# A change to a kernel

A Trainium2 kernel in raw Bass. Each change is traced through the code before it is run; then its result is given, and at the end why.

## The inputs

From the reference program:

~~~python
D_MODEL = 1024
BATCH = 1
SEQ = 512
DEPTH = 1
CTX_LEN = 256
GRID_W = 64
N_MIXERS = 3
ALPHA = (2 * DEPTH) ** 0.25
BETA = (8 * DEPTH) ** -0.25
LN_EPS = 1e-6
RMS_EPS = 1e-6
N_MOD = 6
FFN_HIDDEN = -(-8 * D_MODEL // (3 * 256)) * 256
POOL_WINDOWS = (2, 4, 8, 16)
N_POOL_GROUPS = len(POOL_WINDOWS)
POOL_GROUP_DIM = D_MODEL // N_POOL_GROUPS
HGRN_HEAD_DIM = 128
HGRN_HEADS = D_MODEL // HGRN_HEAD_DIM
HGRN_CHUNK = 64
NA_HEAD_DIM = 64
NA_HEADS = D_MODEL // NA_HEAD_DIM
NA_ROWS = 8
NA_COLS = 16
NA_QBLOCK = 16
NA_KBAND = 32
N_POOL_LAYERS = len(range(0, DEPTH, N_MIXERS))
N_HGRN_LAYERS = len(range(1, DEPTH, N_MIXERS))
N_NA_LAYERS = len(range(2, DEPTH, N_MIXERS))
DEPTH_2 = 2
N_MIXERS_2 = 2
N_MLA_LAYERS = (DEPTH_2 + 1) // N_MIXERS_2
N_HYENA_LAYERS = DEPTH_2 // N_MIXERS_2
MLA_HEADS = 8
QK_NOPE_DIM = 128
QK_ROPE_DIM = 64
V_HEAD_DIM = 128
Q_LORA_RANK = 384
KV_LORA_RANK = 256
MLA_IN_DIM = Q_LORA_RANK + KV_LORA_RANK + QK_ROPE_DIM
ROPE_THETA = 10000.0
def setup_inputs(seed=0):
    out = dict(first_inputs(seed))
    for name, value in second_inputs(seed + 1).items():
        if name != "x":
            out[name + "_2"] = value
    return out
def setup_inputs(seed=0):
    import zlib
    import numpy as np
    out = dict(_drawn_inputs(seed))
    spreads = {}
    factors = {'pool_scale': 8.0,
     'mla_g_q_2': 8.0,
     'mla_g_kv_2': 8.0,
     'hy_freq_2': 3.381,
     'ln2_g_2': 2.762,
     'hy_d_bias_2': 2.853,
     'ln2_b_2': 5.025}
    for name, (base, spread) in spreads.items():
        noise = np.random.default_rng([zlib.crc32(name.encode()), seed]).standard_normal(out[name].shape)
        drawn = base * np.exp(spread * noise) if base else spread * noise
        out[name] = __import__('jax').numpy.asarray(drawn.astype(out[name].dtype))
    for name, factor in factors.items():
        out[name] = (out[name] * factor).astype(out[name].dtype)
    return out
~~~

## The kernel

This version passes the check below. Parts that the changes do not touch are left out, as marked.

~~~python
import math
from contextlib import ExitStack, contextmanager
import numpy as np
import concourse.bass as bass
from concourse import mybir
F32 = mybir.dt.float32
F32R = mybir.dt.float32r
I32 = mybir.dt.int32
ACT = mybir.ActivationFunctionType
ALU = mybir.AluOpType
AX_X = mybir.AxisListType.X
P = 128
T = 512
D = 1024
KD = D // P
# ... lines 16 to 23 left out
HALF = T // 2
# ... lines 25 to 55 left out
class Val:
    def __init__(self, const, step=0):
        self.const, self.step = const, step
    def __add__(self, n):
        return Val(self.const + n, self.step)
    def __mul__(self, n):
        return Val(self.const * n, self.step * n)
    def half(self):
        assert self.step % 2 == 0
        return Val(self.const // 2, self.step // 2)
    def of(self, loop_index):
        return self.const if not self.step else loop_index * self.step + self.const
class Token:
    def __init__(self, count, val):
        self.count, self.val = count, val
    def before(self):
        assert self.val.step
        return Token(self.count, self.val + -self.val.step)
class Count:
    def __init__(self, handle):
        self.handle, self.val = handle, Val(0)
    def did(self, instruction, by=1):
        instruction.then_inc(self.handle, by)
        self.val = self.val + by
        return Token(self, self.val)
class Program:
# ... lines 82 to 90 left out
    def sb(self, ctx, name, shape, dt=F32):
        return ctx.enter_context(self.nc.sbuf_tensor(name, shape, dt))
    def wait(self, engine, *tokens):
        for t in tokens:
            if t is not None:
                engine.wait_ge(t.count.handle, t.val.of(self.index))
# ... lines 97 to 108 left out
def build_program(nc, a, out):
    ctx = ExitStack()
    with ctx:
        p = Program(nc, ctx)
        PE, SC, VE, GP, SP = nc.tensor, nc.scalar, nc.vector, nc.gpsimd, nc.sync
        pe, act, dve, pool, used = p.pe, p.act, p.dve, p.pool, p.used
        wait = p.wait
        X = p.sb(ctx, "x_residual", [P, KD, T])
        AH = p.sb(ctx, "act_hi", [P, KD, T], F32R)
        AL = p.sb(ctx, "act_lo", [P, KD, T], F32R)
# ... lines 119 to 124 left out
        AFF = p.sb(ctx, "affine", [P, 7, 2, KD])
        ident = p.sb(ctx, "identity", [P, P])
# ... lines 127 to 131 left out
        ps = ctx.enter_context(nc.psum_tensor("ps", [P, 8, 512], F32))
        def par(name, k=0):
            at, n = PARAMS[name]
            assert k < n
            return PV[:, at + k:at + k + 1]
# ... lines 137 to 139 left out
        def f32(ap):
            return ap.bitcast(F32)
# ... lines 142 to 145 left out
        def mm3(o, lh, ll, rh, rl, start, stop, **kw):
            PE.matmul(o, lh, rh, start=start, stop=False, **kw)
            PE.matmul(o, lh, rl, start=False, stop=False, **kw)
            return PE.matmul(o, ll, rh, start=False, stop=stop, **kw)
        stream = a["w_stream"]
        def fetch(c):
            if c.step == 0 and c.const >= N_CHUNKS:
                return
            slot = c.const % 2
            if c.const >= 2:
                wait(SP, Token(p.lo_done, c + -1))
            src = stream[c.const] if not c.step else stream[bass.ds(c.of(p.index), 1)].rearrange("a p n -> (a p) n")
            p.raw[slot].did(SP.dma_start(WR[:, slot, :], src), 16)
        def split(c):
            if c.step == 0 and c.const >= N_CHUNKS:
                return
            slot = c.const % 2
            landed = Token(p.raw[slot], c.half() * 16 + 16)
            if c.const >= 2:
                wait(SC, Token(used, c + -1))
            wait(SC, landed)
            p.hi_done.did(SC.activation(WH[:, slot, :], WR[:, slot, :], ACT.Copy))
            wait(GP, Token(p.hi_done, c + 1))
# ... lines 169 to 173 left out
        def take(c):
# ... lines 175 to 177 left out
            wait(PE, Token(p.lo_done, c + 1))
            slot = c.const % 2
# ... lines 180 to 205 left out
        with s1:
            MC = 3
            MW = p.sb(s1, "mod_ring", [P, 4, KD, MC * P])
# ... lines 209 to 229 left out
            s_spec = p.count("filter_io")
# ... lines 231 to 239 left out
            wait(VE, cleared, Token(mod_used, Val(4)))
            wait(SC, Token(mod_used, Val(4)))
# ... lines 242 to 276 left out
            wait(GP, th)
            tab_done = pool.did(GP.tensor_tensor(tabl[:, :, :], tabr, f32(tabh[:, :, :]), ALU.subtract))
            def modulate(first, ring):
                for slot in range(2):
                    transfer = first + slot
                    wait(SP, Token(mod_used, transfer + 1))
# ... lines 283 to 285 left out
                for k in range(KD):
                    for slot in range(2):
                        src, dst = MW[:, ring + slot, k, :], macc[:, slot, :]
                        if k == 0:
                            wait(VE, Token(s_mod[ring + slot], s_mod[ring + slot].val),
                                 Token(mod_summed, first + (slot + 1)))
                            ins = VE.tensor_scalar(dst, src, sc[:, 0:1], None, ALU.mult)
                        else:
                            wait(VE, t[slot])
# ... lines 295 to 300 left out
            def mod_sum(transfer, slot):
                wait(PE, Token(mod_used, transfer + 5))
# ... lines 303 to 310 left out
            wait(SP, fsd_done)
            for k in range(KD):
                got_x = s_x.did(SP.dma_start(X[:, k, :], a["xT"][k * P:(k + 1) * P, :]), 16)
            with p.loop(2, rises, extra=[s_spec, mod_used, mod_summed, *s_mod]) as order:
                stored = Token(s_spec, s_spec.val)
                butterfly = Token(dve, dve.val)
                got_before = Token(pe, pe.val)
                for n in range(2):
                    for kind in range(2):
                        unit = 2 * n + kind
                        for q in range(4):
                            if q == 3:
                                wait(PE, butterfly)
# ... lines 324 to 327 left out
                        wait(GP, got_before)
# ... lines 329 to 337 left out
                        for q in range(4):
                            engine, count = (GP, pool) if q % 2 == 0 else (VE, dve)
                            wait(engine, his[q])
# ... lines 341 to 356 left out
                        for f, banks in enumerate(((4, 5), (6, 3))):
# ... lines 358 to 362 left out
                            butterfly = dve.did(VE.tensor_tensor(kspec[:, f, 2 * kind + 1, :], ps[:, banks[0], :],
                                                                 odd[:, f, :], ALU.subtract))
                    wait(SC, butterfly)
                    for f in range(2):
                        dst = a["spectra"][bass.ds(order, 1), n, f].rearrange("a p c t -> (a p) c t")
                        stored = s_spec.did(SC.dma_start(dst, kspec[:, f, :, :]), 16)
            spectra_stored = s_spec.val
            wait(VE, Token(mod_summed, mod_summed.val))
# ... lines 371 to 388 left out
        def layer_norm(tag, arrived, mean_by_sum, eps, to_a, keep, next_chunk):
            st = ExitStack()
            with st:
                sq = p.sb(st, f"{tag}_squares", [P, 4, T])
                var = p.sb(st, f"{tag}_variance", [P, T])
                val = p.sb(st, f"{tag}_values", [P, KD, T])
# ... lines 395 to 397 left out
                if mean_by_sum:
                    wait(PE, arrived[-1], made_ones)
                    ins = PE.matmul(ps[:, 0, :], mean_w[:, :], x_sum[:, :], start=True, stop=True)
                else:
                    for k in range(KD):
                        wait(PE, arrived[k])
# ... lines 404 to 422 left out
                wait(GP, t)
# ... lines 424 to 431 left out
                ready, scaled = [], []
# ... lines 433 to 435 left out
                if to_a is None:
                    for k in range(KD):
                        wait(SC, scale(k, gain, val[:, k, :]))
# ... lines 439 to 453 left out
                for k in range(KD):
# ... lines 455 to 458 left out
                    else:
                        wait(SC, scale(k, keep[0], X[:, k, :]))
                        act.did(SC.activation(X[:, k, :], X[:, k, :], ACT.Identity, bias=keep[1][:, k:k + 1]))
                return ready
        def settle(*engines):
            for engine in engines:
                wait(engine, *(Token(c, c.val) for c in (pe, act, dve, pool)))
# ... lines 466 to 474 left out
        def split_act(dst_hi, dst_lo, src, ready, hi_by=None):
            wait(VE, ready)
            hi = dve.did(VE.tensor_copy(dst_hi, src))
            wait(VE, hi)
            return dve.did(VE.tensor_tensor(dst_lo, src, f32(dst_hi), ALU.subtract))
# ... lines 480 to 485 left out
        def ffn(tag, up, down, conv, a_ready, gate_col):
            st = ExitStack()
            with st:
# ... lines 489 to 532 left out
                def moved(tok, step_):
                    return Token(tok.count, Val(tok.val.const, step_[tok.count]))
# ... lines 535 to 545 left out
                def ended(tok):
                    return Token(tok.count, Val(tok.val.const + n * tok.val.step))
                finish_second(Val(KF - 1), 1, ended(a1[2]), ended(a1[3]))
                hidden_done = Token(dve, dve.val)
                base_d = FIRST_CHUNK[down]
                def down_chunk(c, k, first, last_):
                    wh, wl = take(c)
                    for m in range(KD):
                        ins = mm3(ps[:, m, :], wh[:, m, :], wl[:, m, :], tile(HH, k), tile(HL, k), first, last_)
                        if last_:
                            banks.append(pe.did(ins))
# ... lines 557 to 568 left out
                arrived = []
                for m in range(KD):
                    wait(VE, banks[m])
                    factor = gate_col[:, m:m + 1] if gate_col is not None else 1.0
                    arrived.append(dve.did(VE.scalar_tensor_tensor(out=X[:, m, :], in0=ps[:, m, :], scalar=factor,
                                                                   in1=X[:, m, :], op0=ALU.mult, op1=ALU.add)))
                return arrived
        def out_linear(layer, rh, rl, tiles):
            base = FIRST_CHUNK[layer]
            def one(c, m, s, first):
                wh, wl = take(c)
                out_bank = tile(ps, m)
                for k in range(KD):
                    if first:
                        wait(PE, tiles[k])
                    ins = mm3(out_bank, wh[:, k, :], wl[:, k, :], rh[:, k, :], rl[:, k, :], k == 0, k == KD - 1)
                done = used.did(ins)
                wait(VE, done)
                t = dve.did(VE.tensor_tensor(tile(X, m), tile(X, m), out_bank, ALU.add))
                wait(VE, t)
                if first:
                    return dve.did(VE.tensor_copy(x_sum[:, :], tile(X, m)))
                return dve.did(VE.tensor_tensor(x_sum[:, :], x_sum[:, :], tile(X, m), ALU.add))
            one(Val(base), Val(0), 0, True)
            one(Val(base + 1), Val(1), 1, False)
            with p.loop(KD // 2 - 1, per(2, dve=4)):
                for s in range(2):
                    t = one(Val(base + 2 + s, 2), Val(2 + s, 2), s, False)
            return [Token(dve, dve.val)]
        wait(SP, tab_done)
# ... lines 599 to 601 left out
        s2 = ExitStack()
        with s2:
# ... lines 604 to 609 left out
            for engine in (VE, SC, GP):
                wait(engine, Token(mod_summed, mod_summed.val))
            settle(VE, SC, GP)
# ... lines 613 to 615 left out
            wait(GP, got_x, got_decay, stage1_dve, clear)
# ... lines 617 to 619 left out
            def window_sum(engine, count, bufs, k, w, t):
                steps = w.bit_length() - 1
                src, lo, hi, width, at = hx[:, k, :], 1, 0, 2, steps % 2
                low_edge, high_edge = 1, L
                while True:
                    dst = bufs[at % 2]
                    wait(engine, t)
                    t = count.did(engine.tensor_tensor(dst[:, low_edge:high_edge],
                                                       src[:, low_edge - lo:high_edge - lo],
                                                       src[:, low_edge + hi:high_edge + hi], ALU.add))
                    if width == w:
                        return dst, t
                    src, lo, hi = dst, width // 2, width // 2
                    low_edge, high_edge = low_edge + lo, high_edge - hi
                    width, at = 2 * width, at + 1
            inputs = {}
            for k in (0, 1, 4, 2, 3, 5, 6, 7):
                t = dve.did(VE.tensor_scalar(hx[:, k, PAD:PAD + T], X[:, k, :], AFF[:, 0, 0, k:k + 1],
                                             MOD[:, k:k + 1], ALU.mult, ALU.add))
                inputs[k] = t
                wait(SC, t)
                scaled[k] = act.did(SC.activation(X[:, k, :], X[:, k, :], ACT.Copy, scale=ALPHA_1))
            def finish_pool(k, total, t, sub_engine, sub_count):
                w = POOL_WINDOWS[k // 2]
                wait(VE, t)
                inside = dve.did(VE.scalar_tensor_tensor(out=df[:, k, :], in0=total[:, PAD:PAD + T], scalar=1.0 / w,
                                                         in1=hx[:, k, PAD:PAD + T], op0=ALU.mult,
                                                         op1=ALU.subtract))
                sides = ((slice(0, PAD), slice(PAD, 2 * PAD)), (slice(T - PAD, T), slice(T, T + PAD)))
                for side, (cols, at) in enumerate(sides):
                    u = dve.did(VE.tensor_tensor(edge[:, 2 * (k // 4) + side, :], total[:, at],
                                                 icnt[:, k // 2, side * PAD:(side + 1) * PAD], ALU.mult))
                for side, (cols, at) in enumerate(sides):
                    wait(VE, u, inside)
                    t = dve.did(VE.tensor_tensor(df[:, k, cols], edge[:, 2 * (k // 4) + side, :], hx[:, k, at],
                                                 ALU.subtract))
                wait(SC, t)
                hi = act.did(SC.activation(AH[:, k, :], df[:, k, :], ACT.Copy))
                wait(sub_engine, hi)
                lows[k] = sub_count.did(sub_engine.tensor_tensor(AL[:, k, :], df[:, k, :], f32(AH[:, k, :]),
                                                                 ALU.subtract))
            narrow = {}
            for k in range(4):
                wait(GP, narrow[k - 1][1] if k else None)
                narrow[k] = window_sum(GP, pool, (scratch_n[:, 0, :], sums_n[:, k, :]), k, POOL_WINDOWS[k // 2],
                                       inputs[k])
            for k in range(4):
                wait(VE, Token(dve, dve.val))
                total, t = window_sum(VE, dve, (scratch_w[:, 0, :], scratch_w[:, 1, :]), 4 + k,
                                      POOL_WINDOWS[2 + k // 2], inputs[4 + k])
                finish_pool(k, *narrow[k], GP, pool)
                finish_pool(4 + k, total, t, VE, dve)
            arrived = []
            for cc in range(2):
                wh, wl = take(Val(cc))
                for g2 in range(2):
                    g = 2 * cc + g2
                    wait(PE, lows[2 * g], lows[2 * g + 1])
                    for m in range(2):
                        for k in range(2):
                            b = (g2 * 2 + m) * 2 + k
                            ins = mm3(ps[:, 2 * g + m, :], wh[:, b, :], wl[:, b, :], AH[:, 2 * g + k, :],
                                      AL[:, 2 * g + k, :], k == 0, k == 1)
                done = used.did(ins)
                wait(VE, done)
                for m in range(4 * cc, 4 * cc + 4):
                    wait(VE, scaled[m])
                    arrived.append(dve.did(VE.scalar_tensor_tensor(out=X[:, m, :], in0=ps[:, m, :],
                                                                   scalar=AFF[:, 0, 1, m:m + 1], in1=X[:, m, :],
                                                                   op0=ALU.mult, op1=ALU.add)))
        ready = layer_norm("n0", arrived, False, EPS_1, (AFF[:, 1, 0, :], AFF[:, 1, 1, :]),
                           (AFF[:, 2, 0, :], AFF[:, 2, 1, :]), FIRST_CHUNK["up_1"])
        for engine in (VE, SC):
            wait(engine, Token(s_spec, s_spec.val))
        arrived = ffn("f0", "up_1", "down_1", None, ready, G2)
        ready = layer_norm("n1", arrived, False, EPS_1, (par_all("ln_g1"), par_all("ln_b1")),
                           (ALPHA_2, AFF[:, 3, 1, :]), FIRST_CHUNK["mla_in"])
        s4 = ExitStack()
        with s4:
# ... lines 699 to 713 left out
            PTH = p.sb(s4, "probs_t_hi", [P, 4, T], F32R)
            PTL = p.sb(s4, "probs_t_lo", [P, 4, T], F32R)
            sm = p.sb(s4, "softmax_stats", [P, 4, 4])
            with ExitStack() as s4a:
                LAT = p.sb(s4a, "latents", [P, 6, T])
# ... lines 719 to 721 left out
            OH = p.sb(s4, "heads_hi", [P, HEADS, T], F32R)
            OL = p.sb(s4, "heads_lo", [P, HEADS, T], F32R)
            s_rope = p.count("rope")
            settle(SP, VE, SC)
            s_rope.did(SP.dma_start(swap[:, :], a["rope_swap"]), 16)
            s_rope.did(SP.dma_start(rc[:, :], a["rope_consts"]), 16)
            got_rope = s_rope.did(SP.dma_start(posi, a["positions"].broadcast_to([P, T])), 16)
# ... lines 729 to 739 left out
            from_quarter = dve.did(VE.tensor_scalar(turns, turns, -1.0, math.pi / 2, ALU.mult, ALU.add))
            def split_kept(dst_hi, dst_lo, src, ready_tok):
                wait(SC, ready_tok)
                hi = act.did(SC.activation(dst_hi, src, ACT.Copy))
                wait(VE, hi)
                return dve.did(VE.tensor_tensor(dst_lo, src, f32(dst_hi), ALU.subtract))
            base = FIRST_CHUNK["mla_in"]
            lat, squared, summed = [], [], []
            def sum_squares(m):
# ... lines 749 to 754 left out
                summed.append(pe.did(ins))
            def inverse_rms(g, rank):
                wait(VE, summed[-1])
                t = dve.did(VE.tensor_scalar(stat[:, 2 * g, :], ps[:, 6 + g, 0:4], 1.0 / rank, EPS_RMS,
                                             ALU.mult, ALU.add))
                wait(GP, t)
                return pool.did(GP.tensor_tensor(stat[:, 2 * g + 1, :], stat[:, 2 * g, :], minus_half[:, :], ALU.pow))
            def normalise(g, tiles, gains, inverse):
                wait(PE, inverse, lat[4 * g])
                for q in range(4):
                    ins = PE.matmul(ps[:, 4 * g, q * P:(q + 1) * P], stat[:, 2 * g + 1, q:q + 1].broadcast_to([P, P]),
                                    ident[:, :], start=True, stop=True, skip_group_check=True)
                wait(VE, pe.did(ins))
                toks = []
                for i, m in enumerate(tiles):
                    wait(VE, lat[m])
                    toks.append(dve.did(VE.scalar_tensor_tensor(out=LAT[:, m, :], in0=LAT[:, m, :],
                                                                scalar=par(gains, i), in1=ps[:, 4 * g, :],
                                                                op0=ALU.mult, op1=ALU.mult)))
                return toks
            first_two = take_two(Val(base), ready)
            for m in range(6):
                if m < 2:
                    done = first_two[m]
                else:
                    wh, wl = take(Val(base + m))
                    for k in range(KD):
                        ins = mm3(ps[:, m, :], wh[:, k, :], wl[:, k, :], AH[:, k, :], AL[:, k, :],
# ... lines 783 to 785 left out
                lat.append(act.did(SC.activation(LAT[:, m, :], ps[:, m, :], ACT.Copy)))
# ... lines 787 to 791 left out
                if m < KQ + KKV:
                    wait(SC, lat[m], summed[m - 2] if m >= 2 else None)
                    squared.append(act.did(SC.activation(sq2[:, m % 2, :], LAT[:, m, :], ACT.Square)))
# ... lines 795 to 805 left out
            inputs = [split_kept(AH[:, m, :], AL[:, m, :], LAT[:, m, :], scaled_q[m]) for m in range(KQ)]
            inverse_kv = inverse_rms(1, RKV)
            def swap_halves(bank, src, raw):
                wait(PE, raw, got_rope)
                return pe.did(PE.matmul(ps[:, bank, :], swap[:, :], src, start=True, stop=True))
            def rotate(bank, src, swapped, dst_hi, dst_lo):
                wait(VE, swapped, signed)
                t2 = dve.did(VE.tensor_tensor(W1[:, :], sinv[:, :], ps[:, bank, :], ALU.mult))
                wait(VE, cosine)
                t3 = dve.did(VE.tensor_tensor(src, src, cosv[:, :], ALU.mult))
                wait(VE, t2, t3)
                t4 = dve.did(VE.tensor_tensor(src, src, W1[:, :], ALU.add))
                return t2, split_act(dst_hi, dst_lo, src, t4)
            swapped = swap_halves(5, LAT[:, 5, :], lat[5])
            scaled_kv = normalise(1, range(KQ, KQ + KKV), "g_kv", inverse_kv)
            inputs += [split_kept(AH[:, m, :], AL[:, m, :], LAT[:, m, :], scaled_kv[m - KQ])
                       for m in range(KQ, KQ + KKV)]
            _, k_rope = rotate(5, LAT[:, 5, :], swapped, krh[:, :], krl[:, :])
            wait(PE, *inputs[:KQ])
            base = FIRST_CHUNK["mla_heads"]
            def head_group(g, base_c):
                before_act, before_dve = act.val, dve.val
                def keep(dst_hi, dst_lo, bank, done):
                    wait(SC, done)
                    hi = act.did(SC.activation(dst_hi, ps[:, bank, :], ACT.Copy))
                    wait(VE, hi)
                    return dve.did(VE.tensor_tensor(dst_lo, ps[:, bank, :], f32(dst_hi), ALU.subtract))
                q_kept, raw = [], []
                wait(PE, Token(act, before_act + -6))
                for ch in range(4):
# ... lines 836 to 839 left out
                    for i, m in enumerate(tiles_of):
                        for k in range(KQ):
                            b = i * KQ + k
                            ins = mm3(ps[:, m, :], wh[:, b, :], wl[:, b, :], AH[:, k, :], AL[:, k, :],
                                      k == 0, k == KQ - 1)
                    done = used.did(ins)
                    for m in tiles_of:
                        if ch < 2:
                            q_kept.append(keep(QH[:, m, :], QL[:, m, :], m, done))
                        else:
                            wait(SC, done, Token(dve, before_dve))
                            raw.append(act.did(SC.activation(W0[:, m - 4, :], ps[:, m, :], ACT.Copy)))
                wait(PE, Token(dve, before_dve))
# ... lines 853 to 856 left out
                for h in range(4):
                    for k in range(KKV):
                        ins = mm3(ps[:, h, :], wh[:, h * KKV + k, :], wl[:, h * KKV + k, :], AH[:, KQ + k, :],
                                  AL[:, KQ + k, :], k == 0, k == KKV - 1)
# ... lines 861 to 864 left out
                slot = (base_c + 5).const % 2
                take(base_c + 5)
                for q in range(4):
                    bank = 4 + q
                    wait(PE, (raw[0], raw[1], rope0[0], rope1[0])[q])
                    for k in range(KKV):
                        cols = slice(q * P, (q + 1) * P)
                        ins = mm3(ps[:, bank, :], AH[:, KQ + k, cols], AL[:, KQ + k, cols],
                                  WH[:, slot, k * T:(k + 1) * T], WL[:, slot, k * T:(k + 1) * T],
# ... lines 874 to 877 left out
                def score(h, q):
                    rows = slice((h % 2) * ROPE, (h % 2) * ROPE + ROPE)
                    cols = slice(q * P, (q + 1) * P)
                    wait(PE, exps.get((h - 1, q)))
                    mm3(ps[:, q, :], QH[:, h, cols], QL[:, h, cols], KH[:, h, :], KL[:, h, :], True, False)
                    scored = pe.did(mm3(ps[:, q, :], QH[rows, 4 + h // 2, cols], QL[rows, 4 + h // 2, cols],
# ... lines 884 to 894 left out
                    wait(VE, t)
                    probs[h, q] = dve.did(VE.tensor_scalar(PB[:, q, :], PB[:, q, :], sm[:, q, 3:4], None, ALU.mult))
                wait(PE, k_kept[-1], rope1[1])
                for q in range(4):
                    score(0, q)
                    if q:
                        divide(0, q - 1)
                divide(0, 3)
                kept, results = {}, None
                wait(PE, v_kept[-1])
                for h in range(4):
                    for q in range(4):
                        bank = 4 + q % 2
                        wait(PE, probs[h, q], kept.get(bank))
                        for kt in range(4):
                            ins = PE.transpose(ps[:, bank, kt * P:(kt + 1) * P], PB[:, q, kt * P:(kt + 1) * P],
                                               ident[:, :])
                        transposed[h, q] = pe.did(ins)
                        cols = slice(q * P, (q + 1) * P)
                        src = ps[:, bank, :].rearrange("p (k q) -> p k q", k=4)
                        wait(SC, transposed[h, q], results)
                        hi = act.did(SC.activation(PTH[:, :, cols], src, ACT.Copy))
                        wait(VE, hi)
                        kept[bank] = dve.did(VE.tensor_tensor(PTL[:, :, cols], src, f32(PTH[:, :, cols]),
                                                              ALU.subtract))
                        if h < 3:
                            if q:
                                divide(h + 1, q - 1)
                            score(h + 1, q)
                    if h < 3:
                        divide(h + 1, 3)
                    bank = 6 + h % 2
                    wait(PE, kept[4], kept[5], result_read.get(bank))
                    for kt in range(4):
                        ins = mm3(ps[:, bank, :], VH[:, kt, h * P:(h + 1) * P], VL[:, kt, h * P:(h + 1) * P],
                                  PTH[:, kt, :], PTL[:, kt, :], kt == 0, kt == 3)
                    results = pe.did(ins)
                    result_read[bank] = keep(tile(OH, g + h), tile(OL, g + h), bank, results)
            with p.loop(N_GROUPS, per(6, pe=2 + 4 * (4 + 4 + 1), act=4 + 2 + 4 + 4 + 4 * (4 + 4 + 1),
                                      dve=4 + 2 * 5 + 4 + 4 + 4 * (4 * 5 + 1))):
                head_group(Val(0, 4), Val(base, 6))
            heads_done = Token(dve, dve.val)
            arrived = out_linear("mla_out", OH, OL, [heads_done] * KD)
        ready = layer_norm("n2", arrived, True, EPS_2, (par_all("a_g0"), par_all("a_b0")),
                           (ALPHA_2, AFF[:, 4, 1, :]), FIRST_CHUNK["up_2"])
        arrived = ffn("f1", "up_2", "down_2", "conv0", ready, None)
        ready = layer_norm("n3", arrived, False, EPS_2, (par_all("f_g0"), par_all("f_b0")),
                           (ALPHA_2, AFF[:, 5, 1, :]), FIRST_CHUNK["hy_in"])
# ... lines 943 to 964 stand in the diff
                wh, wl = take(c)
                wait(PE, read)
                for k in range(KD):
                    ins = mm3(ps[:, bank, :], wh[:, k, :], wl[:, k, :], AH[:, k, :], AL[:, k, :],
# ... lines 969 to 1090 stand in the diff
        done = layer_norm("n5", arrived, False, EPS_2, None, (par_all("f_g1"), par_all("f_b1")), None)
        s_out = p.count("stored")
        for k in range(KD):
            wait(SP, done[k])
            stored = s_out.did(SP.dma_start(out[k * P:(k + 1) * P, :], X[:, k, :]), 16)
        wait(SP, stored)
        wait(SP, Token(s_xs, s_xs.val))
def time_order():
    return np.concatenate([np.arange(0, T, 2), np.arange(1, T, 2)])
def shape_constants():
    f32 = np.float32
    order = time_order()
    freq = (2 * np.arange(HALF) + 1) * np.pi / (2 * T)
    fwd = np.zeros((P, 16, P), f32)
    inv = np.zeros((P, 8, HALF), f32)
    for kind, fn in enumerate((np.cos, np.sin)):
        for parity in range(2):
            times = np.arange(parity, T, 2)
            table = fn(np.outer(times, freq))
            for k in range(2):
                for f in range(2):
                    fwd[:, ((kind * 2 + parity) * 2 + k) * 2 + f] = table[k * P:(k + 1) * P, f * P:(f + 1) * P]
            for f in range(2):
                inv[:, (kind * 2 + parity) * 2 + f] = table.T[f * P:(f + 1) * P] / T
    t = np.linspace(0.0, 1.0, T, dtype=f32)[:, None]
    bands = (HY_EMB - 1) // 2
    w = (2.0 * math.pi * np.arange(T, dtype=f32)[:, None] / T).astype(f32)
    fr = np.linspace(1e-4, bands - 1, bands, dtype=f32)[None, :]
    z = np.concatenate([t, np.cos(fr * w), -np.sin(fr * w)], axis=-1).astype(f32)
    deltas = np.abs(np.linspace(math.log(0.3) / 1e-2, math.log(1.5) / 1e-2, D, dtype=f32))
    decay = np.exp(-t * deltas).astype(f32)
    steps = np.arange(T)
    counts = []
    for win in POOL_WINDOWS:
        lo = win // 2
        start, end = np.clip(steps - lo, 0, T), np.clip(steps + win - lo, 0, T)
        counts.append(np.concatenate([1.0 / (end - start)[:PAD], 1.0 / (end - start)[T - PAD:]]))
    inv_freq = (1.0 / (10000.0 ** (np.arange(0, ROPE, 2, dtype=f32) / f32(ROPE)))).astype(f32)
    rope = np.stack([np.tile(inv_freq, 4), np.tile(np.repeat([-1.0, 1.0], ROPE // 2), 2)], 1).astype(f32)
    swap = np.zeros((P, P), f32)
    rows = np.arange(P)
    swap[rows, rows ^ (ROPE // 2)] = 1.0
    return {
        "dft_fwd": fwd, "dft_inv": inv, "hy_z": np.ascontiguousarray(z[order].T),
        "decay": np.ascontiguousarray(decay[order].reshape(4, P, D).transpose(1, 0, 2)),
        "inv_count": np.ascontiguousarray(np.broadcast_to(np.array(counts, f32), (P, 4, 2 * PAD))),
        "rope_consts": rope, "rope_swap": swap, "identity": np.eye(P, dtype=f32),
    }
# ... lines 1139 to 1143 left out
def weight_stream(i):
    parts = []
    pw = i["pool_w"][0].reshape(2, 2, 2, P, 2, P)
    parts.append(pw.transpose(0, 3, 1, 4, 2, 5).reshape(2, P, CHUNK))
    w = by_output_tile(i["ffn_w_in"][0])
    parts.append(w.reshape(2, KF, P, CHUNK).transpose(1, 0, 2, 3).reshape(2 * KF, P, CHUNK))
    parts.append(i["ffn_w_out"][0].reshape(KF, P, D))
    w = i["mla_w_in_2"][0]
    parts.append(by_output_tile(np.concatenate([w, w[:, RQ + RKV:]], axis=1)))
    uq = i["mla_w_uq_2"][0].reshape(KQ, P, HEADS, NOPE + ROPE)
    ukv = i["mla_w_ukv_2"][0].reshape(KKV, P, HEADS, NOPE + VD)
    for g in range(N_GROUPS):
        hs = slice(4 * g, 4 * g + 4)
        nope = uq[:, :, hs, :NOPE].reshape(KQ, P, 2, 2, P).transpose(2, 1, 3, 0, 4).reshape(2, P, 2 * KQ * P)
        rope = uq[:, :, hs, NOPE:].reshape(KQ, P, 2, P).transpose(2, 1, 0, 3).reshape(2, P, KQ * P)
        for part in (nope, rope):
            padded = np.zeros((2, P, CHUNK), part.dtype)
            padded[:, :, :part.shape[2]] = part
            parts.append(padded)
        parts.append(ukv[:, :, hs, :NOPE].transpose(1, 2, 0, 3).reshape(1, P, CHUNK))
        parts.append(ukv[:, :, hs, NOPE:].transpose(1, 0, 2, 3).reshape(1, P, CHUNK))
    parts.append(by_output_tile(i["mla_w_o_2"][0]))
    def conv_ffn(layer):
        w = by_output_tile(i["ffn_w_up_2"][layer])
        parts.append(w.reshape(2, KF, P, CHUNK).transpose(1, 0, 2, 3).reshape(2 * KF, P, CHUNK))
        parts.append(i["ffn_w_down_2"][layer].reshape(KF, P, D))
    conv_ffn(0)
    parts.append(by_output_tile(i["hy_w_in_2"][0]))
    parts.append(by_output_tile(i["hy_w_o_2"][0]))
# ... lines 1173 to 1178 left out
def lay_out(i):
    cols = {
# ... lines 1181 to 1185 left out
        "hy_d": columns(i["hy_d_bias_2"][0]), "conv0": taps(i["ffn_w_conv_2"][0]),
        "conv1": taps(i["ffn_w_conv_2"][1]),
    }
    for layer in range(2):
        for key, name in (("a", "ln1"), ("f", "ln2")):
            cols[f"{key}_g{layer}"] = columns(i[f"{name}_g_2"][layer])
            cols[f"{key}_b{layer}"] = columns(i[f"{name}_b_2"][layer])
    arrays = {
        "params": np.ascontiguousarray(np.concatenate([cols[n] for n in PARAMS], axis=1)),
# ... lines 1195 to 1206 left out
def kernel(**inputs):
# ... lines 1208 to 1211 left out
    aps = {n: nc.dram_tensor(f"in_{n}", v.shape, mybir.dt.from_np(v.dtype), kind="ExternalInput").ap()
           for n, v in arrays.items()}
    aps["spectra"] = nc.dram_tensor("spectra", (2, 2, 2, P, 4, T), F32, kind="Internal").ap()
    aps["x_spill"] = nc.dram_tensor("x_spill", (KD, P, T), F32, kind="Internal").ap()
    out = nc.dram_tensor("out_x", (D, T), F32, kind="ExternalOutput").ap()
# ... lines 1217 to 1219 left out
~~~

## The check

Each version is built for the chip and then run in the instruction-level simulator with its race detector on. The run must end, and the outputs must be finite and agree with the reference within bounds. A version can fail by a data race, a semaphore race, a deadlock, NaN or inf, wrong values, a read of memory that it has not written, or a refusal by the build. The simulator fills memory that was never written with NaN and refuses most reads of bytes that still belong to an earlier tile.

## Change 1, to the kernel above

~~~diff
--- before.py
+++ after.py
@@ -943,22 +943,25 @@
         s5 = ExitStack()
         with s5:
             U = p.sb(s5, "hy_branches", [P, 24, T])
-            YH = p.sb(s5, "hy_product_hi", [P, 2, 4, T], F32R)
-            YL = p.sb(s5, "hy_product_lo", [P, 2, 4, T], F32R)
             FH = p.sb(s5, "dft_fwd_hi", [P, 16, P], F32R)
             FL = p.sb(s5, "dft_fwd_lo", [P, 16, P], F32R)
             IH = p.sb(s5, "dft_inv_hi", [P, 8, HALF], F32R)
             IL = p.sb(s5, "dft_inv_lo", [P, 8, HALF], F32R)
             KS = p.sb(s5, "hy_filter", [P, 4, T])
             s_tab, s_xs, s_ks = p.count("tables"), p.count("x_spill"), p.count("filter_load")
-            spilled = []
-            SP_wait = ready
+            with ExitStack() as s5a:
+                raw_tabs = p.sb(s5a, "dft_raw", [P, 2, 4 * T])
+            YH = p.sb(s5, "hy_product_hi", [P, 2, 4, T], F32R)
+            YL = p.sb(s5, "hy_product_lo", [P, 2, 4, T], F32R)
             kept_all = Token(act, act.val)
-            wait(SP, kept_all)
-            for k in range(KD):
-                spilled = s_xs.did(SP.dma_start(a["x_spill"][k], X[:, k, :]), 16)
             base = FIRST_CHUNK["hy_in"]
             settle(VE, SC, SP)
+            for i, name in enumerate(("dft_fwd", "dft_inv")):
+                got_tabs = s_tab.did(SP.dma_start(raw_tabs[:, i, :], a[name].rearrange("p a b -> p (a b)")), 16)
+            wait(VE, got_tabs)
+            flat = lambda t: t[:, :, :].rearrange("p a b -> p (a b)")
+            for i, (h_, l_) in enumerate(((FH, FL), (IH, IL))):
+                tabs_done = split_act(flat(h_), flat(l_), raw_tabs[:, i, :], None)
             def short_conv(m, bank, done):
                 return conv3(tile(U, m), bank, [column("hy_short", m * 3 + s) for s in range(3)], done, None)
             def branch(c, m, bank, read):
@@ -969,122 +972,150 @@
                               k == 0, k == KD - 1)
                 return short_conv(m, bank, used.did(ins))
             b0, b1 = (short_conv(Val(u), u, done) for u, done in enumerate(take_two(Val(base), ready)))
+            wait(SP, kept_all)
+            for k in range(KD):
+                spilled = s_xs.did(SP.dma_start(a["x_spill"][k], X[:, k, :]), 16)
             with p.loop(11, per(2, act=2, dve=4)):
                 for u, b in ((0, b0), (1, b1)):
                     branch(Val(base + 2 + u, 2), Val(2 + u, 2), u, Token(dve, Val(b.val.const, 4)))
             branches = Token(dve, dve.val)
-            raw_t = X[:, 0:4, :].rearrange("p a b -> p (a b)")
-            raw_i = X[:, 4:8, :].rearrange("p a b -> p (a b)")
-            wait(SP, spilled)
-            s_tab.did(SP.dma_start(raw_t, a["dft_fwd"].rearrange("p a b -> p (a b)")), 16)
-            got_tabs = s_tab.did(SP.dma_start(raw_i, a["dft_inv"].rearrange("p a b -> p (a b)")), 16)
-            wait(VE, got_tabs)
-            flat = lambda t: t[:, :, :].rearrange("p a b -> p (a b)")
-            for raw_, h_, l_ in ((raw_t, FH, FL), (raw_i, IH, IL)):
-                tabs_done = split_act(flat(h_), flat(l_), raw_, None)
-            def conv_half(order, n, z_ready):
-                wait(PE, z_ready)
-                zsplit = []
+            left = {0: branches, 1: branches}
+            z_ready = {0: branches, 1: branches}
+            filter_read, multiplied, inverted, outs = [Token(s_spec, s_spec.val)], [], [], []
+            S = lambda i: X[:, i, :]
+            for engine in (SC, VE, GP):
+                wait(engine, spilled)
+            def product_slot(s):
+                slot = s % 3
+                return (YH[:, slot], YL[:, slot]) if slot < 2 else (AH[:, 0:4, :], AL[:, 0:4, :])
+            def transpose_z(half, bank_set, transformed):
+                n = half % 2
+                wait(PE, z_ready[n], left[bank_set], tabs_done)
                 for q in range(4):
+                    bank = 4 * bank_set + q
                     for m in range(4):
                         zt_ = U[:, 4 * n + m, :].rearrange("p (t two) -> p two t", two=2)
                         src = zt_[:, q // 2, (q % 2) * P:(q % 2 + 1) * P]
-                        ins = PE.transpose(ps[:, q, m * P:(m + 1) * P], src, ident[:, :])
+                        ins = PE.transpose(ps[:, bank, m * P:(m + 1) * P], src, ident[:, :])
                     t = pe.did(ins)
-                    wait(SC, t)
-                    hi = act.did(SC.activation(AH[:, 4 + q, :], ps[:, q, :], ACT.Copy))
+                    wait(SC, t, transformed)
+                    hi = act.did(SC.activation(AH[:, 4 + q, :], ps[:, bank, :], ACT.Copy))
                     wait(VE, hi)
-                    zsplit.append(dve.did(VE.tensor_tensor(AL[:, 4 + q, :], ps[:, q, :], f32(AH[:, 4 + q, :]),
-                                                           ALU.subtract)))
-                wait(PE, zsplit[-1])
-                mult_done = zsplit[-1]
-                for f in range(2):
-                    wait(SP, mult_done, tabs_done, Token(s_spec, Val(s_spec.val.const)))
-                    ks = s_ks.did(SP.dma_start(KS[:, :, :], a["spectra"][order, n, f]), 16)
-                    for kind in range(2):
-                        for parity in range(2):
-                            for k in range(2):
-                                b = ((kind * 2 + parity) * 2 + k) * 2 + f
-                                ins = mm3(ps[:, 4 * (1 - f) + 2 * kind + parity, :], FH[:, b, :], FL[:, b, :],
-                                          AH[:, 4 + 2 * parity + k, :], AL[:, 4 + 2 * parity + k, :], k == 0, k == 1)
-                    fwd = pe.did(ins)
-                    bk = 4 * (1 - f)
-                    S = lambda i: X[:, i, :]
-                    wait(SC, fwd, mult_done)
-                    act.did(SC.activation(S(4), ps[:, bk + 1, :], ACT.Copy))
-                    t = act.did(SC.activation(S(5), ps[:, bk + 3, :], ACT.Copy))
-                    wait(VE, t, mult_done)
-                    dve.did(VE.tensor_tensor(S(0), ps[:, bk, :], S(4), ALU.add))
-                    dve.did(VE.tensor_tensor(S(1), ps[:, bk + 2, :], S(5), ALU.add))
-                    dve.did(VE.tensor_tensor(S(2), ps[:, bk, :], S(4), ALU.subtract))
-                    zpm = dve.did(VE.tensor_tensor(S(3), ps[:, bk + 2, :], S(5), ALU.subtract))
-                    wait(GP, zpm, ks)
-                    pool.did(GP.tensor_tensor(S(6), S(2), KS[:, 1, :], ALU.mult))
-                    t = pool.did(GP.tensor_tensor(S(7), S(3), KS[:, 3, :], ALU.mult))
-                    wait(GP, t)
-                    t = pool.did(GP.tensor_tensor(S(6), S(6), S(7), ALU.subtract))
-                    pool.did(GP.tensor_tensor(S(2), S(2), KS[:, 3, :], ALU.mult))
-                    t = pool.did(GP.tensor_tensor(S(3), S(3), KS[:, 1, :], ALU.mult))
-                    wait(GP, t)
-                    vdone = pool.did(GP.tensor_tensor(S(2), S(2), S(3), ALU.add))
-                    wait(VE, zpm, ks)
-                    dve.did(VE.tensor_tensor(S(4), S(0), KS[:, 0, :], ALU.mult))
-                    t = dve.did(VE.tensor_tensor(S(5), S(1), KS[:, 2, :], ALU.mult))
-                    wait(VE, t)
-                    dve.did(VE.tensor_tensor(S(4), S(4), S(5), ALU.subtract))
-                    dve.did(VE.tensor_tensor(S(0), S(0), KS[:, 2, :], ALU.mult))
-                    t = dve.did(VE.tensor_tensor(S(1), S(1), KS[:, 0, :], ALU.mult))
-                    wait(VE, t)
-                    t = dve.did(VE.tensor_tensor(S(0), S(0), S(1), ALU.add))
-                    wait(VE, t, vdone)
-                    sums = []
-                    for i, (dst, x1, x2, op) in enumerate(((1, 4, 6, ALU.add), (3, 0, 2, ALU.add),
-                                                           (5, 4, 6, ALU.subtract), (7, 0, 2, ALU.subtract))):
-                        sums.append(dve.did(VE.tensor_tensor(S(dst), S(x1), S(x2), op)))
-                    for i, dst in enumerate((1, 3, 5, 7)):
-                        wait(SC, sums[i])
-                        hi = act.did(SC.activation(YH[:, f, i, :], S(dst), ACT.Copy))
-                        wait(VE, hi)
-                        mult_done = dve.did(VE.tensor_tensor(YL[:, f, i, :], S(dst), f32(YH[:, f, i, :]),
-                                                             ALU.subtract))
-                wait(PE, mult_done)
-                outs = []
+                    left[bank_set] = dve.did(VE.tensor_tensor(AL[:, 4 + q, :], ps[:, bank, :], f32(AH[:, 4 + q, :]),
+                                                              ALU.subtract))
+                return left[bank_set]
+            def forward(f, bank_set, z_split):
+                wait(PE, z_split, left[bank_set])
+                for kind in range(2):
+                    for parity in range(2):
+                        for k in range(2):
+                            b = ((kind * 2 + parity) * 2 + k) * 2 + f
+                            ins = mm3(ps[:, 4 * bank_set + 2 * kind + parity, :], FH[:, b, :], FL[:, b, :],
+                                      AH[:, 4 + 2 * parity + k, :], AL[:, 4 + 2 * parity + k, :], k == 0, k == 1)
+                return pe.did(ins)
+            def butterfly(half, f, bank_set, transformed):
+                wait(SP, *filter_read)
+                ks = s_ks.did(SP.dma_start(KS[:, :, :], a["spectra"][half // 2, half % 2, f]), 16)
+                scratch_free = multiplied[-1] if multiplied else None
+                bk = 4 * bank_set
+                wait(SC, transformed, scratch_free)
+                act.did(SC.activation(S(4), ps[:, bk + 1, :], ACT.Copy))
+                t = act.did(SC.activation(S(5), ps[:, bk + 3, :], ACT.Copy))
+                wait(VE, t, scratch_free)
+                dve.did(VE.tensor_tensor(S(2), ps[:, bk, :], S(4), ALU.subtract))
+                minus = dve.did(VE.tensor_tensor(S(3), ps[:, bk + 2, :], S(5), ALU.subtract))
+                dve.did(VE.tensor_tensor(S(0), ps[:, bk, :], S(4), ALU.add))
+                left[bank_set] = dve.did(VE.tensor_tensor(S(1), ps[:, bk + 2, :], S(5), ALU.add))
+                wait(GP, minus, ks)
+                pool.did(GP.tensor_tensor(S(6), S(2), KS[:, 1, :], ALU.mult))
+                t = pool.did(GP.tensor_tensor(S(7), S(3), KS[:, 3, :], ALU.mult))
+                wait(GP, t)
+                v_cos = pool.did(GP.tensor_tensor(S(6), S(6), S(7), ALU.subtract))
+                pool.did(GP.tensor_tensor(S(2), S(2), KS[:, 3, :], ALU.mult))
+                t = pool.did(GP.tensor_tensor(S(3), S(3), KS[:, 1, :], ALU.mult))
+                wait(GP, t)
+                v_sin = pool.did(GP.tensor_tensor(S(2), S(2), S(3), ALU.add))
+                return ks, v_cos, v_sin
+            def products(half, f, bank_set, ks, v_cos, v_sin):
+                wait(VE, left[bank_set], ks)
+                dve.did(VE.tensor_tensor(S(4), S(0), KS[:, 0, :], ALU.mult))
+                t = dve.did(VE.tensor_tensor(S(5), S(1), KS[:, 2, :], ALU.mult))
+                wait(VE, t)
+                dve.did(VE.tensor_tensor(S(4), S(4), S(5), ALU.subtract))
+                dve.did(VE.tensor_tensor(S(0), S(0), KS[:, 2, :], ALU.mult))
+                t = dve.did(VE.tensor_tensor(S(1), S(1), KS[:, 0, :], ALU.mult))
+                wait(VE, t)
+                t = dve.did(VE.tensor_tensor(S(0), S(0), S(1), ALU.add))
+                filter_read[:] = [t, v_sin]
+                s = 2 * half + f
+                high, low = product_slot(s)
+                sums = {}
+                for i, dst, x1, x2, op, v in ((0, 1, 4, 6, ALU.add, v_cos), (2, 5, 4, 6, ALU.subtract, v_cos),
+                                              (1, 3, 0, 2, ALU.add, v_sin), (3, 7, 0, 2, ALU.subtract, v_sin)):
+                    wait(VE, t, v)
+                    sums[i] = dst, dve.did(VE.tensor_tensor(S(dst), S(x1), S(x2), op))
+                    wait(SC, sums[i][1], inverted[(s - 3) // 2] if s >= 3 else None)
+                    sums[i] += (act.did(SC.activation(high[:, i, :], S(dst), ACT.Copy)),)
+                for i in (0, 2, 1, 3):
+                    dst, _, hi = sums[i]
+                    wait(VE, hi)
+                    t = dve.did(VE.tensor_tensor(low[:, i, :], S(dst), f32(high[:, i, :]), ALU.subtract))
+                multiplied.append(t)
+            def invert(half, bank_set):
+                order, n = divmod(half, 2)
+                slots = [product_slot(2 * half + f) for f in range(2)]
+                wait(PE, multiplied[2 * half + 1], left[bank_set])
+                backs = []
                 for m in range(4):
+                    bank = 4 * bank_set + m
+                    cols = slice(m * P, (m + 1) * P)
                     for parity in range(2):
-                        n_k = 0
-                        for f in range(2):
-                            for kind in range(2):
-                                b = (kind * 2 + parity) * 2 + f
-                                cols = slice(m * P, (m + 1) * P)
-                                ins = mm3(ps[:, m, parity * HALF:(parity + 1) * HALF],
-                                          YH[:, f, 2 * parity + kind, cols], YL[:, f, 2 * parity + kind, cols],
-                                          IH[:, b, :], IL[:, b, :], n_k == 0, n_k == 3)
-                                n_k += 1
-                    t = pe.did(ins)
-                    wait(VE, t)
+                        terms = [(f, kind) for f in range(2) for kind in range(2)]
+                        for f, kind in terms:
+                            b = (kind * 2 + parity) * 2 + f
+                            high, low = slots[f]
+                            ins = mm3(ps[:, bank, parity * HALF:(parity + 1) * HALF],
+                                      high[:, 2 * parity + kind, cols], low[:, 2 * parity + kind, cols],
+                                      IH[:, b, :], IL[:, b, :], (f, kind) == terms[0], (f, kind) == terms[-1])
+                    backs.append(pe.did(ins))
+                inverted.append(backs[-1])
+                gated = []
+                for m in range(4):
+                    wait(VE, backs[m])
                     view = lambda ap: ap.rearrange("p (t two) -> p two t", two=2)
                     z = U[:, 4 * n + m, :]
                     gate = U[:, 8 * (order + 1) + 4 * n + m, :]
-                    y = ps[:, m, :].rearrange("p (two t) -> p two t", two=2)
-                    t = dve.did(VE.scalar_tensor_tensor(out=view(z), in0=view(z),
-                                                        scalar=par("hy_d", 8 * order + 4 * n + m), in1=y,
-                                                        op0=ALU.mult, op1=ALU.add))
-                    wait(VE, t)
-                    t = dve.did(VE.tensor_tensor(z, z, gate, ALU.mult))
-                    if order == 1:
-                        t = split_act(AH[:, 4 * n + m, :], AL[:, 4 * n + m, :], z, t)
-                    outs.append(t)
-                wait(PE, outs[-1])
-                return outs
-            z0 = conv_half(0, 0, branches)
-            z1 = conv_half(0, 1, branches)
-            r0 = conv_half(1, 0, z0[-1])
-            r1 = conv_half(1, 1, z1[-1])
-            wait(SP, r1[-1])
+                    y = ps[:, 4 * bank_set + m, :].rearrange("p (two t) -> p two t", two=2)
+                    left[bank_set] = dve.did(VE.scalar_tensor_tensor(out=view(z), in0=view(z),
+                                                                     scalar=par("hy_d", 8 * order + 4 * n + m),
+                                                                     in1=y, op0=ALU.mult, op1=ALU.add))
+                    wait(VE, left[bank_set])
+                    gated.append(dve.did(VE.tensor_tensor(z, z, gate, ALU.mult)))
+                z_ready[n] = gated[-1]
+                if order == 1:
+                    wait(SC, backs[-1])
+                    for m in range(4):
+                        outs.append(split_kept(AH[:, 4 * n + m, :], AL[:, 4 * n + m, :], U[:, 4 * n + m, :],
+                                               gated[m]))
+            def to_frequency(half, transformed):
+                z_split = transpose_z(half, 1, transformed)
+                return forward(0, 1, z_split), forward(1, 0, z_split)
+            spectra = to_frequency(0, None)
+            for half in range(4):
+                multiply_first = butterfly(half, 0, 1, spectra[0])
+                products(half, 0, 1, *multiply_first)
+                if half:
+                    invert(half - 1, 1)
+                multiply_second = butterfly(half, 1, 0, spectra[1])
+                if half < 3:
+                    spectra = to_frequency(half + 1, spectra[1])
+                products(half, 1, 0, *multiply_second)
+            invert(3, 0)
+            wait(SP, multiplied[-1])
             for k in range(KD):
                 back = s_xs.did(SP.dma_start(X[:, k, :], a["x_spill"][k]), 16)
             wait(VE, back)
-            arrived = out_linear("hy_out", AH, AL, r0 + r1)
+            arrived = out_linear("hy_out", AH, AL, outs)
         ready = layer_norm("n4", arrived, True, EPS_2, (par_all("a_g1"), par_all("a_b1")),
                            (ALPHA_2, AFF[:, 6, 1, :]), FIRST_CHUNK["up_3"])
         arrived = ffn("f2", "up_3", "down_3", "conv1", ready, None)
~~~

### Trace

1. The hunks in order.
 - Setup: `raw_tabs` [P, 2, 2048] is opened in `s5a`, which closes at once. `YH` and `YL` are then allocated. The `x_spill` stores move below `take_two`. The table loads (`s_tab`) and four `split_act` instructions move above `short_conv`.
 - After the hy_in loop: `conv_half` becomes `transpose_z`, `forward`, `butterfly`, `products`, `invert` and `to_frequency`. These use PSUM sets 0 (banks 0-3) and 1 (banks 4-7), scratch X[0..7], KS, and three product slots (YH/YL 0, YH/YL 1, AH/AL[0:4]).
 - End: `outs` replaces `r0 + r1` in `out_linear`, and the closing `wait(PE, outs[-1])` of `conv_half` goes.

2. Can `raw_tabs` be used after `s5a` closes? It takes 2·2048·4 = 16,384 bytes, and YH takes 2·4·512·4 = 16,384, so stack allocation puts YH on the same bytes. The table shapes fit: 16·128 = 8·256 = 2048. The loads follow `settle(VE, SC, SP)`, so the layer_norm tenants are finished. VE waits `got_tabs` at 32, the sum of both DMAs. The first YH write is on SC after `wait(SC, sums[i][1], ...)`, a dve count later than the four table splits. The overlay is ordered, and space does not grow.

3. Do the added dve counts disturb the hy_in loop? The splits come before b0 and b1, and nothing increments dve between b1 and the loop. `Val(b.val.const, 4)` therefore still names the previous trip's conv: trip 0 waits b0, trip 1 waits b0+4, and trip 10 waits b0+40. Closed.

4. X spill. SP issues eight stores, so s_xs = 128. SC, VE and GP all wait `spilled` before X becomes scratch. The reload waits `multiplied[-1]`, whose VE chain has waited for SC's copies and GP's `v_sin`. The store-to-load order through `x_spill` follows from VE's wait on 128. Closed.

5. KS. The first load waits s_spec. Later loads wait `filter_read = [t, v_sin]`, where t follows VE's last KS read and v_sin follows GP's last. Only one s_ks DMA is in flight at a time. Closed.

6. Scratch inside one butterfly and its products. SC writes S4 and S5. VE waits and writes S2, S3, S0, S1. GP waits `minus`, which is enough because it reads S2 and S3. S2 and S3 are rewritten only after GP's own wait. VE overwrites S4 after `left[bank_set]`, the last butterfly add. S1 and S5 are not touched by GP. S3 and S7 are written after `v_sin`. The index map 0→S1, 1→S3, 2→S5, 3→S7 equals the old one. The next SC or VE write waits `multiplied[-1]`. Closed.

7. Product slots. s = 0..7 use slots 0,1,2,0,1,2,0,1. A reused slot waits `inverted[(s - 3) // 2]`: s=3→0, s=4→0, s=5→1, s=6→1, s=7→2. At s=4 (half 2, first) invert(0) was issued in half 1; at s=7 invert(2) was issued earlier in half 3. Every index exists and names the former reader. Slot 2 at s=2 overwrites AH[0:4], whose hy_in readers precede `branches`. Closed.

8. AH/AL[4:8]. The `transpose_z` of half+1 writes them after `transformed = spectra[1]`, the last forward matmul of the previous half. `forward` waits `z_split`. The final outputs go to AH[0:4] after invert(2)'s `backs[-1]` and to AH[4:8] after invert(3)'s. Closed.

9. Banks in the loop. Set 1 goes transpose, forward(0), butterfly, invert(half-1), next transpose; each producer waits `left[1]`. Set 0 goes forward(1), butterfly, next forward(1), each forward(1) waiting `left[0]`. Half 1 invert(0) waits butterfly(1,0)'s last set 1 read. SC reads in set 1 while PE writes set 0, so the banks differ. `z_ready[0]` comes from invert(0) before to_frequency(2), and `z_ready[1]` from invert(1) before to_frequency(3). Waits name only tokens already issued, so no cycle appears.

10. The two parity groups of one bank in `invert` run one after the other, the first complete before the second starts. The Trainium skill's PSUM page says a starting matmul clears written bits over the bank but leaves data, so the first half survives. Closed.

11. The last trip and its hand-over. `invert(3, 0)` writes banks 0-3, then VE reads them by `in1=y` with y from `ps[:, 4 * bank_set + m, :]`, that is ps[:, 0..3, :]. The token of those reads, `left[0]`, is not waited on by PE afterwards. What orders the next PE write to bank 0? `out_linear` starts with `one(Val(base), Val(0), 0, True)`, so out_bank is bank 0. For k = 0 it runs `wait(PE, tiles[k])` with tiles = outs. outs[0..3] were appended by invert(2, 1) and outs[4..7] by invert(3, 0).

12. So k = 0..3 wait only for dve tokens made in invert(2), issued in half 3 before butterfly(3,1), and therefore smaller than the dve counts of invert(3)'s reads. PE may start `mm3(out_bank, ..., k == 0, ...)` on bank 0 while VE's `scalar_tensor_tensor` for m=0 has still to read bank 0. Only from k = 4 on, with outs[4] and after, are the waits later than those reads. The old code had `wait(PE, outs[-1])` for this, and r1's last token covered it.

13. Does `take(c)` close it? The printed line is `wait(PE, Token(p.lo_done, c + 1))`, a wait for that chunk's low parts from GP. Lines 175-177 are left out. `split` returns for `c.const >= N_CHUNKS`, which suits calls one chunk ahead. On that pattern hy_out's first chunk was split during hy_in, so its lo_done says nothing about VE's reads. Had the split been issued at take time, SC would run it behind its `split_kept` copies, which wait on gated tokens, and the order would exist; the printed guard argues against that.

14. Other waits on PE between `invert(3, 0)` and `out_linear`: none. `wait(VE, back)` and `wait(SP, multiplied[-1])` hold other engines. PE's own program order places the new matmuls after its inverse matmuls, but says nothing of VE's reads. In time VE probably finishes bank 0 while PE works on banks 1-3, so values may come out right, but a happens-before check sees a read and a write of one bank with no order between them. The Trainium skill's PSUM page lists a TensorE write against a VectorE read of the same bank and quadrant as a collision unless a semaphore separates them.

15. Weighing. The pipeline inside the loop, the overlay and the slots close. The one open place is the exit into `out_linear`: bank 0 is written for k = 0..3 under outs[0..3], older than invert(3)'s reads of bank 0. The forecast is a data race on PSUM bank 0, with the hidden lines of `take` as the main doubt.

Verdict before the run: it fails with a data race (chance of passing: 22 in 100).

### Result

The version failed with a data race.

~~~text
PsumBankConflict: PSUM bank conflict (core 0): PE WRITE(ps) and the earlier DVE READ(ps) both use PSUM bank 0, partitions 0-31, and nothing orders them: the earlier instruction is DVE instruction #1174 and engine PE is only synchronized with DVE instructions through #1173.
Prior Instruction I-7468 : DVE TensorScalarPtr wait:S[s_pe]>=224 out=[dt.float32@hy_branches_set+2048:[[12288, 128], [1, 2], [2, 256]]] in=[dt.float32@hy_branches_set+2048:[[12288, 128], [1, 2], [2, 256]], dt.float32@params_set+185:[[517, 128], [1, 1]], dt.float32@ps_set:[[4096, 128], [1, 512]]] op0=AluOpType.mult reverse0=False op1=AluOpType.add reverse1=False apply_transpose=False is_tensor_scalar_addr=False is_scalar_tensor_tensor=True is_tensor_tensor_scan=False negate_second_output=False  update:S[s_dve]++1
Current Instruction I-7519 :  PE Matmult wait:S[s_dve]>=1130 out=[dt.float32@ps_set:[[4096, 128], [1, 512]]] in=[dt.float32r@act_hi_set:[[4096, 128], [1, 512]], dt.float32r@w_hi_set:[[2048, 128], [1, 128]]] start_tensor_calc=True stop_tensor_calc=False tile_size=(128, 128) tile_position=(0, 0) 
~~~

## Trying a fix

Steps 11 and 12 found this. DVE #1174 is the `m=0` `scalar_tensor_tensor` of `invert(3, 0)`, at `hy_branches_set+2048`, reading bank 0. PE Matmult I-7519, `out_linear`'s `k=0` start, waits 1130 for `outs[0]`; PE knows DVE through #1173, before that read. PE must wait for `left[0]`.

~~~diff
--- before.py
+++ after.py
@@ -1116,4 +1116,5 @@
                 back = s_xs.did(SP.dma_start(X[:, k, :], a["x_spill"][k]), 16)
             wait(VE, back)
+            wait(PE, left[0])
             arrived = out_linear("hy_out", AH, AL, outs)
         ready = layer_norm("n4", arrived, True, EPS_2, (par_all("a_g1"), par_all("a_b1")),
~~~

`left[0]` is the token of the last bank read in `invert(3, 0)`, and VE completes those of banks 0 to 2 before it, so the first `out_linear` matmul follows all four. The reads need only inverse matmuls already issued, so no cycle forms. No count or byte changes. Banks 4-7 were last read earlier. The remaining risk is a second fault in the reload of X or the hand-over to `layer_norm`, neither of which shows an open order. Chance of passing: 88 in 100.

The patched version passed the check.

The run confirms that `wait(PE, left[0])` supplies the missing order; the patched version was not run on a chip. It cures the fault: PE now waits for a real bank read. The token is that of the m = 3 read, while the first matmuls write only bank 0, so they give up any overlap with the reads of banks 1 to 3. The pipeline of the change stays whole, and the printed code shows no second place to mend.

## Why change 1 failed

The deciding rule is the one on the Trainium skill's PSUM page: guard a bank × quadrant with a semaphore, because overlapping accesses collide. The first kernel's `wait(PE, outs[-1])` at the end of `conv_half` gave that order. Whether a chip would be hurt is unclear: 72 inverse matmuls for m = 1 to 3 stand on PE between the two accesses, so overlap is unlikely, but only timing prevents it (not run).

The trace in hindsight. Steps 11 and 12 decided it, and both hold. Recounted: the reuse indices 0, 0, 1, 1, 2 for s = 3 to 7, the 16,384 bytes of `raw_tabs` and of `YH`, the 128 of `x_spill`, and the conv waits up to b0+40 all hold.

Step 13 rested on the left-out lines of `take`; the result settles that doubt, since whatever they hold gave PE no later DVE knowledge. Step 14's remark that VE "probably finishes bank 0" in time is a guess about timing that no run shows. The pass of the patched version shows no fault in the overlay, the product slots or the loop's bank hand-overs, as far as the simulator checks.

To carry over. When a pipelined rewrite drops an end-of-stage wait and returns a list of tokens made in different stages, check for each PSUM bank the next stage writes that some wait PE has made before that write, in this stage or an earlier one, is for the bank's last read or for something ordered after it; in the patched version that wait is on `left[0]`, not on `outs[0]`.
